# Multi-layer transformer forward pass with pooled, windowed, gated-linear and latent attention

A Trainium2 kernel in raw Bass, and a series of changes to it. Each change is traced through the code, then its result is given.

The kernel streams its weights as 1024-column units through six SBUF slots. ScalarE writes the high part of each unit, VectorE writes the low remainder, and the tensor engine multiplies high and low parts into PSUM. In the last layer's input projection, twelve feature chunks rotate through PSUM banks 0 to 3 and are evacuated into proj, counted by evac. A gate matmul on proj[0:16, 2, :] feeds a log-decay computed by VectorE and ScalarE, and GpSimd turns its running sums into per-level decay exponents for gated linear attention. The engines are ordered by explicit semaphores: split_hi_done, split_done, units_done and evac for the stream, gate_z, gate_zb, softplus_done, gate_summed and the decay counters for the gate. VectorE also counts many of its own instructions on a chain called own, and settle waits for that whole count.

## The inputs

The reference program's inputs, by name, type and shape:

~~~text
x: float32 [1, 256, 1024]
p: float32 [1, 1, 256, 256]
rel_bias: float32 [32, 8]
g_mix_pre: float32 [1, 1024]
g_mix_post: float32 [1, 1024]
g_ffn_pre: float32 [1, 1024]
g_ffn_post: float32 [1, 1024]
w_in: float32 [1, 1024, 2048]
w_pool: float32 [1, 4, 128, 128]
pool_scale: float32 [1, 512]
w_out: float32 [1, 1024, 1024]
w_up: float32 [1, 1024, 5632]
conv_w: float32 [1, 3, 2816]
conv_b: float32 [1, 2816]
w_down: float32 [1, 2816, 1024]
w_ple: float32 [1, 256, 1024]
w_ple_gate: float32 [1, 1024, 1024]
ev_w_in_2: float32 [1, 1024, 2304]
ev_conv_w_2: float32 [1, 3, 512]
ev_sinks_2: float32 [1, 8]
ev_w_out_2: float32 [1, 1024, 1024]
od_w_in_2: float32 [1, 1024, 1968]
od_gla_w_gate_2: float32 [1, 16, 256]
od_gla_b_gate_2: float32 [1, 256]
od_gla_norm_g_2: float32 [1, 128]
od_mla_q_norm_g_2: float32 [1, 256]
od_mla_w_uq_2: float32 [1, 256, 384]
od_mla_kv_norm_g_2: float32 [1, 128]
od_mla_w_ukv_2: float32 [1, 128, 768]
od_w_out_2: float32 [1, 1024, 1024]
ffn_w_gate_2: float32 [2, 1024, 2816]
ffn_w_up_2: float32 [2, 1024, 2816]
ffn_w_down_2: float32 [2, 2816, 1024]
ln_mix_g_2: float32 [2, 1024]
ln_mix_b_2: float32 [2, 1024]
ln_ffn_g_2: float32 [2, 1024]
ln_ffn_b_2: float32 [2, 1024]
~~~

## The kernel

This version passes the check below. Parts that the changes do not touch are left out, as marked.

~~~python
from contextlib import ExitStack
import math
import numpy as np
import concourse.bass as bass
from concourse import mybir
F32 = mybir.dt.float32
F32R = mybir.dt.float32r
U8 = mybir.dt.uint8
ALU = mybir.AluOpType
ACT = mybir.ActivationFunctionType
AX_X = mybir.AxisListType.X
P = 128
SEQ = 256
D = 1024
NCH = D // P
PLE = 256
HEADS, DH = 8, 64
D_FF = 2816
NFF = D_FF // P
ALPHA = 4.0 ** 0.25
RMS_EPS, LN_EPS = 1e-6, 1e-5
BUCKETS, MAX_DISTANCE = 32, 128
GLA_H, GLA_CHUNK, GLA_TAU = 4, 64, 16.0
MLA_H, MLA_QK = 4, 96
NEG = -1e30
UNIT = 1024
SLOTS = 6
U_IN = 0
U_OUT = U_IN + 16
U_FFN1 = U_OUT + 8
U_PLE = U_FFN1 + 3 * NFF
U_EV_IN = U_PLE + 10
U_EV_OUT = U_EV_IN + 18
U_FFN2 = U_EV_OUT + 8
U_OD_IN = U_FFN2 + 3 * NFF
U_MLA = U_OD_IN + 16
U_OD_OUT = U_MLA + 2
U_FFN3 = U_OD_OUT + 8
UNITS = U_FFN3 + 3 * NFF
# ... lines 40 to 46 left out
N_VEC = _at
LEVELS = (0, 1, 2, 4, 8, 16, 32, 64)
class Cursor:
    def __init__(self):
        self.n, self.turn, self.per = 0, None, 0
    def at(self, more=0):
        n = self.n + more
        return n if self.turn is None else self.turn * self.per + n
    def enter(self, turn, per):
        self.turn, self.per, self.start = turn, per, self.n
    def leave(self, turns):
        assert self.n - self.start == self.per, (self.n, self.start, self.per)
        self.n, self.turn = self.start + self.per * turns, None
class Chain:
    def __init__(self, eng, sem):
        self.eng, self.sem, self.count = eng, sem, Cursor()
    def done(self, ins):
        self.count.n += 1
        return ins.then_inc(self.sem, 1)
    def settle(self):
        self.eng.wait_ge(self.sem, self.count.at())
def build(nc, d, out):
    with ExitStack() as ctx:
        def sb(name, shape, dt=F32):
            return ctx.enter_context(nc.sbuf_tensor(name, shape, dt))
        def sem(name):
            return ctx.enter_context(nc.semaphore(name))
# ... lines 74 to 108 left out
        ps = ctx.enter_context(nc.psum_tensor("ps", [P, 8, 512], F32))
        scratch = nc.dram_tensor("bias_rows", (HEADS, 384), F32, kind="Internal")
# ... lines 111 to 143 left out
        S = {n: sem(n) for n in names}
        raw_loaded = [sem(f"raw_loaded_{s}") for s in range(SLOTS)]
        EV_IN, EV_EVEN, EV_ODD = 0, 14, 14 + 19
        x_loaded = [sem(f"x_loaded_{i}") for i in range(4)]
        POOL_CONSTS = 8
        level_bank = (0, 2, 6, 0, 2, 6, 6, 0)
        STATISTICS = (2, 2, 2, 2, 2, 2, 4, 8, 2, 2)
        def bank(b, a=0, n=512):
            return ps[:, b, a:a + n]
        def chunk(b, c):
            return ps[:, b, c * SEQ:c * SEQ + SEQ]
        def acc(c):
            return chunk(c // 2, c % 2)
        def pair(t, i):
            return t[:, 2 * i:2 * i + 2, :]
        def bank2(b):
            return ps[:, b, :].rearrange("p (c t) -> p c t", c=2)
        def vcol(name, c, n=1):
            at = VEC[name] + c
            return vec[:, at:at + n]
        def fp(ap):
            return ap.bitcast(F32)
        def over(ap, n):
            return ap.unsqueeze(1).to_broadcast([ap.shape[0], n, ap.shape[1]])
        def halves(t, m):
            v = t.rearrange("p (g r) -> p g r", r=2 * m)
            return v[:, :, 0:m], v[:, :, m:2 * m]
        def quarters(t):
            v = t.rearrange("p (a q r) -> p a q r", a=2, q=4)
            return [v[:, :, i, :] for i in range(4)]
# ... lines 174 to 201 left out
        def _(pool):
            def inverse_root(i):
                n = STATISTICS[i]
                pool.wait_ge(S["var_ready"], i + 1)
                m = pool.tensor_tensor(tok_rinv[:, 0:n], tok_var[:, 0:n], minus_half[:, 0:n], ALU.pow)
                if i == 2:
                    m.then_inc(S["pool_step"], 1)
                    pool.wait_ge(S["pool_step"], 1)
                    m = pool.tensor_copy(tok_ffn[:], tok_rinv[:, 0:2])
                if i == 3:
                    m.then_inc(S["pool_step"], 1)
                    pool.wait_ge(S["pool_step"], 2)
                    m = pool.tensor_tensor(tok_rinv[:, 0:2], tok_rinv[:, 0:2], tok_ffn[:], ALU.mult)
                m.then_inc(S["tok_rinv_ready"], 1)
# ... lines 216 to 218 left out
            pool.memset(minus_half[:], -0.5).then_inc(S["pool_const"], 1)
            pool.memset(pad_b[:, :, 0:16], 0.0).then_inc(S["pool_const"], 1)
            pool.memset(pad_c[:, :, 0:16], 0.0).then_inc(S["pool_const"], 1)
            pool.memset(u_pad[:, :, 0:16], 0.0).then_inc(S["pool_const"], 1)
            inverse_root(0)
            pool.wait_ge(S["table_copied"], 1)
            pool.dma_start(scratch.ap().rearrange("h (a b) -> h a b", a=2), table).then_inc(S["table_stored"], 16)
            pool.wait_ge(S["table_stored"], 16)
            pool.dma_start(skew[:], bass.AP(scratch, 0, [[1, P], [384, HEADS], [1, SEQ]])
                           ).then_inc(S["skew_loaded"], 16)
            pool.wait_ge(S["late_loaded"], 16 * len(late_consts))
            pool.tensor_copy(gmask[:], gmask_f).then_inc(S["pool_const"], 1)
            for i in range(1, 6):
                inverse_root(i)
            pool.memset(gk, 0.0).then_inc(S["pool_step"], 1)
            pool.wait_ge(S["gate_zb"], 1)
            pool.memset(gq[0], 0.0).then_inc(S["pool_step"], 1)
            pool.memset(gq[1], 0.0).then_inc(S["pool_step"], 1)
            pool.wait_ge(S["gate_summed"], 1)
            inverse_root_at = 2
            for i in range(1, 9):
                if i > 2:
                    pool.wait_ge(S["decay_exp"], i - 2)
                m, g = LEVELS[min(i, 7)], gdd[:, i % 2, :]
                bl, br = halves(gb, m)
                dl, dr = halves(g, m)
                ref = bl[:, :, m - 1:m].to_broadcast(list(bl.shape))
                b, dd = quarters(gb), quarters(g)
                if i < 7:
                    pool.tensor_tensor(dl, ref, bl, ALU.subtract).then_inc(S["pool_step"], 1)
                    pool.tensor_tensor(dr, br, ref, ALU.subtract).then_inc(S["decay_ready"], 1)
                elif i == 7:
                    pool.tensor_tensor(dl, ref, bl, ALU.subtract).then_inc(S["pool_step"], 1)
                    pool.tensor_copy(dr, br).then_inc(S["decay_ready"], 1)
                else:
                    pool.tensor_tensor(dd[0], b[0][:, :, 63:64].to_broadcast(list(b[0].shape)), b[0], ALU.subtract
                                       ).then_inc(S["pool_step"], 1)
                    pool.wait_ge(S["pool_step"], 5 + 8)
                    pool.tensor_tensor(dd[0], dd[0], b[1][:, :, 63:64].to_broadcast(list(b[0].shape)), ALU.add
                                       ).then_inc(S["pool_step"], 1)
                    pool.tensor_tensor(dd[1], b[1][:, :, 63:64].to_broadcast(list(b[0].shape)), b[1], ALU.subtract
                                       ).then_inc(S["pool_step"], 1)
                    pool.tensor_copy(dd[2], b[2]).then_inc(S["pool_step"], 1)
                    pool.tensor_tensor(dd[3], b[3], b[2][:, :, 63:64].to_broadcast(list(b[0].shape)), ALU.add
                                       ).then_inc(S["decay_ready"], 1)
                if i == inverse_root_at:
                    inverse_root(6)
            for i in range(7, len(STATISTICS)):
                inverse_root(i)
        @block.tensor
        def _(pe):
            unit, sq_count, hidden, head_count = Cursor(), Cursor(), Cursor(), Cursor()
            def take():
                pe.wait_ge(S["split_done"], unit.at(1))
                return unit.n % SLOTS
            def given(last):
                last.then_inc(S["units_done"], 1)
                unit.n += 1
            def three(o, wh, wl, xh, xl, start, stop, **kw):
                pe.matmul(o, wh, xh, start=start, stop=False, **kw)
                pe.matmul(o, wh, xl, start=False, stop=False, **kw)
                return pe.matmul(o, wl, xh, start=False, stop=stop, **kw)
            def first_chunks(o, p, operand):
                slots = (unit.n % SLOTS, (unit.n + 1) % SLOTS)
                for part in (((0,), (1,)) if operand == 0 else ((0, 1),)):
                    pe.wait_ge(S["split_done"], unit.at(part[-1] + 1))
                    for k in range(NCH):
                        if k % 2 == 0:
                            pe.wait_ge(S["norm_hi"], 4 * operand + k // 2 + 1)
                        w = slice(k * P, k * P + P)
                        for i in part:
                            s, dst = slots[i], (o, p)[i]
                            pe.matmul(dst, w_hi[:, s, w], op_hi[:, k, :], start=k == 0, stop=False)
                            pe.matmul(dst, w_lo[:, s, w], op_hi[:, k, :], start=False, stop=False)
                for k in range(NCH):
                    if k % 2 == 0:
                        pe.wait_ge(S["operand_ready"], 4 * operand + k // 2 + 1)
                    w = slice(k * P, k * P + P)
                    m = [pe.matmul(dst, w_hi[:, s, w], op_lo[:, k, :], start=False, stop=k == NCH - 1)
                         for dst, s in zip((o, p), slots)]
                for last in m:
                    given(last)
            def out_chunk(o):
                s = take()
                for k in range(NCH):
                    w = slice(k * P, k * P + P)
                    m = three(o, w_hi[:, s, w], w_lo[:, s, w], op_hi[:, k, :], op_lo[:, k, :], k == 0, k == NCH - 1)
                given(m)
# ... lines 307 to 345 left out
            def square_mean(b):
                def src(c):
                    if c % 4 == 0:
                        sums[0] += 1
                        pe.wait_ge(S["sq_summed"], sums[0])
                    return sq[:, c, :]
                token_means(b, [(0, 0, [lambda c=c: src(c) for c in (0, 1, 4)])])
            sums = [0]
            def spread(places):
                spreads[0] += 1
                pe.wait_ge(S["tok_rinv_ready"], spreads[0])
                for i, (col, b, at) in enumerate(places):
                    m = pe.matmul(bank(b, at, P), tok_rinv[:, col:col + 1].to_broadcast([P, P]), ident[:],
                                  start=True, stop=True)
                m.then_inc(S["spread_done"], 1)
            spreads = [0]
            def mean_square(b):
                square_mean(b)
                spread([(0, b, SEQ), (1, b, SEQ + P)])
            def feed_forward(operand, norm=False):
                def up(c):
                    out_chunk(chunk(4 + 2 * c, 0))
                    out_chunk(chunk(5 + 2 * c, 0))
                def down(c, j, first=False, last=False):
                    pe.wait_ge(S["h_ready"], j)
                    in_chunk(h_hi[:, c, :], h_lo[:, c, :], first, last)
# ... lines 372 to 401 left out
                def filler(c, half):
                    pe.wait_ge(S["mix_ready"], mixed(c))
                    in_chunk(mix_hi[:, c, :], mix_lo[:, c, :], c == order[0], c == order[-1], half=half)
# ... lines 405 to 444 left out
            def bias_tile(h):
                if h >= 4:
                    pe.wait_ge(S["bias_copied"], h - 3)
                else:
                    pe.wait_ge(S["evac"], EV_IN + 9 + h)
                pe.matmul(bank(h % 4, 0, P), flip[:], skew[:, h, P:SEQ], start=True, stop=True)
                pe.matmul(bank(h % 4, P, SEQ), flip[:], skew[:, h, :], start=True, stop=True
                          ).then_inc(S["flip_done"], 1)
            for c in range(12):
                if c >= 4:
                    pe.wait_ge(S["evac"], EV_IN + c - 3)
                if c == 0:
                    first_chunks(chunk(0, 0), chunk(1, 0), 0)
# ... lines 458 to 476 left out
            m.then_inc(S["pool_mixed"], 1)
            pe.wait_ge(S["evac"], EV_IN + 14)
            attention(
                HEADS,
# ... lines 481 to 499 left out
            for c in range(17):
                if c >= 4:
                    pe.wait_ge(S["evac"], EV_EVEN + c - 3)
                if c == 0:
                    first_chunks(chunk(0, 0), chunk(1, 0), 3)
                elif c > 1:
                    out_chunk(chunk(c % 4, 0))
            token_unit(128, op_hi, op_lo, 0, 8, True)
            pe.wait_ge(S["evac"], EV_EVEN + 19)
            attention(
                HEADS,
# ... lines 511 to 520 left out
            def level(i):
# ... lines 522 to 527 left out
                for a in range(2):
                    for t in range(2):
                        at = a * SEQ + t * P
                        if i:
                            mm = pe.matmul(bank(b + a, t * SEQ, SEQ), gk[:, i % 2, at:at + P],
                                           gq[i % 2][:, 2 * a + t, :, :], start=True, stop=True)
                            continue
                        for h in range(2):
                            r = slice(h * 64, h * 64 + 64)
                            mm = pe.matmul(bank(b + h, (2 * a + t) * P, P), proj[r, 6 + a, t * P:t * P + P],
                                           proj[r, 4 + a, t * P:t * P + P], start=True, stop=True)
                mm.then_inc(S["level_done"], 1)
            for c in range(12):
                if c >= 4:
                    pe.wait_ge(S["evac"], EV_ODD + c - 3)
                if c == 0:
                    first_chunks(chunk(0, 0), chunk(1, 0), 5)
                elif c > 1:
                    out_chunk(chunk(c % 4, 0))
                if c == 2:
                    pe.wait_ge(S["evac"], EV_ODD + 1)
                    for a in range(2):
                        m = pe.matmul(chunk(7, a), w_gate[:, a * P:a * P + P], proj[0:16, 2, :], start=True, stop=True)
                    m.then_inc(S["gate_z"], 1)
            pe.wait_ge(S["mla_sq"], 1)
            token_means(6, [(0, 1, [sq[:, 4, :], sq[:, 5, :]]), (2, 2, [sq[:, 6, :]])])
            pe.wait_ge(S["evac"], EV_ODD + 12)
            for i in range(4):
                token_unit(512, op_hi, op_lo, 2 * i, 2, i == 3)
                if i == 2:
                    pe.wait_ge(S["rinv_ready"], 1)
                    pe.wait_ge(S["gate_zb"], 1)
                level(i)
                if i == 0:
                    spread([(j, 6, j * P) for j in range(4)])
            level(4)
# ... lines 564 to 575 left out
            pe.wait_ge(S["level_kept"], 5)
            pe.wait_ge(S["evac"], EV_ODD + 14)
            for h in range(MLA_H):
                w = slice(h * P, h * P + P)
# ... lines 580 to 590 left out
            def across():
                pe.wait_ge(S["decayed"], 8)
                pe.wait_ge(S["level_kept"], 7)
                for a in range(2):
                    m = pe.matmul(bank(6, a * SEQ, SEQ), gk[:, 0, a * SEQ:a * SEQ + P], gq[0][:, 2 * a + 1, :, :],
                                  start=True, stop=True)
                m.then_inc(S["level_done"], 1)
# ... lines 598 to 607 left out
            def gla_statistic():
                pe.wait_ge(S["gla_sq"], 2)
                token_means(4, [(2 * h, 2, [sq[:, h, :]]) for h in range(GLA_H)])
# ... lines 611 to 627 left out
        def _(act):
            own = Chain(act, S["act_step"])
            unit, split, head_count, hidden = (Cursor() for _ in range(4))
            def split_hi():
                s, turn = split.n % SLOTS, split.n // SLOTS
                act.wait_ge(raw_loaded[s], 16 * turn + 16 if split.turn is None else split.turn * 16 + (16 * turn + 16))
                if split.turn is not None or split.n >= SLOTS:
                    act.wait_ge(S["units_done"], split.at(1 - SLOTS))
                act.activation(w_hi[:, s, :], raw[:, s, :], ACT.Copy).then_inc(S["split_hi_done"], 1)
                split.n += 1
            def step(ahead=True):
                if ahead:
                    split_hi()
                unit.n += 1
            def unit_done():
                act.wait_ge(S["units_done"], unit.at())
            def acc_complete(b):
                if b < 3:
                    accs[0] += 1
                    act.wait_ge(S["acc_done"], accs[0])
                else:
                    unit_done()
            accs = [0]
            def squares(i, src):
                act.activation(pair(sq, i), src, ACT.Square).then_inc(S["sq_ready"], 1)
# ... lines 653 to 665 left out
            def operand_hi_plus(shift, layer):
# ... lines 667 to 671 left out
                seen["scaled"] += 4
            def copy_out(dst, src, func=ACT.Copy, scale=1.0):
                act.activation(dst, src, func, scale=scale).then_inc(S["evac"], 1)
            def probs(g, sink=None):
                r = g % 2
# ... lines 677 to 683 left out
            def attention(n, fillers, sink=None, between={}):
                h0 = head_count.n
                for t in range(n + 2):
                    if t >= 2:
                        g = h0 + t - 2
                        act.wait_ge(S["probT_done"], g + 1)
                        if g >= 2:
                            act.wait_ge(S["heads_done"], g - 1)
                        act.activation(probT[:, g % 2, :], bank(6, 0, 384), ACT.Copy).then_inc(S["probT_copied"], 1)
                    for _ in range(fillers[t]):
                        step()
# ... lines 695 to 699 left out
            def feed_forward(convolve, late=0):
                j0 = hidden.n
                def hidden_chunk(c, j, up=True):
                    step(ahead=not skip[0])
                    skip[0] -= skip[0] > 0
                    if not convolve:
                        unit_done()
                        act.activation(gate[:, c, :], chunk(4 + 2 * c, 0), ACT.Silu).then_inc(S["gate_act"], 1)
                    step(ahead=not skip[0])
                    skip[0] -= skip[0] > 0
# ... lines 710 to 732 left out
            def layer_norm_squares():
                accs[0] += 3
                for i in range(4):
                    act.wait_ge(S["centred"], ln[0] * 4 + i + 1)
                    squares(i, pair(y, i))
                ln[0] += 1
# ... lines 739 to 753 left out
            for c in range(12):
                step()
            unit_done()
            for name, ap in late_consts:
                act.dma_start(ap, d[name]).then_inc(S["late_loaded"], 16)
            for i in range(4):
                step()
                for h in (2 * i, 2 * i + 1):
                    act.wait_ge(S["flip_done"], h + 1)
                    act.activation(bias[:, h, :], bank(h % 4, 0, 384), ACT.Copy).then_inc(S["bias_copied"], 1)
            unit_done()
            for t in range(2):
                copy_out(vtok[:, t, :], bank(4 + t), scale=tok_rinv[:, t:t + 1])
            attention(HEADS, [1, 1, 1, 0, 1, 0, 1, 0, 1, 2])
            for b in range(4):
# ... lines 769 to 771 left out
            act.wait_ge(S["late_loaded"], 16 * len(late_consts))
            act.activation(p_hi, pt[:], ACT.Copy).then_inc(S["p_hi_done"], 1)
            feed_forward(True)
            for b in range(4):
# ... lines 776 to 780 left out
            for c in range(NCH):
                step()
                unit_done()
                act.activation(sq[:, c, :], chunk(4 + (c + 1) % 4, 0), ACT.Sigmoid).then_inc(S["sig_done"], 1)
            operand_hi(x, "x_ready")
            for c in range(17):
                step()
                unit_done()
                copy_out(proj[:, c, :] if c < 16 else swa_k, chunk(c % 4, 0))
            step()
            unit_done()
            for t in range(2):
                copy_out(vtok[:, t, 0:P], bank(4 + t, 0, P))
            attention(HEADS, [1, 1, 1, 0, 1, 0, 1, 0, 1, 2], sink=lambda h: h // 2 + 4 * (h % 2))
            layer_norm_squares()
            operand_hi_plus("ln_mix_b", 0)
            feed_forward(False)
            layer_norm_squares()
            operand_hi_plus("ln_ffn_b", 0)
            def decay(i):
                act.wait_ge(S["decay_ready"], i)
                if i > 2:
                    act.wait_ge(S["decayed"], i - 2)
                act.activation(gee[:, i % 2, :], gdd[:, i % 2, :], ACT.Exp, scale=1.0 / GLA_TAU
                               ).then_inc(S["decay_exp"], 1)
            places = (2, 8, 9, 10, 11, 0, 1, 3)
            for c in range(12):
                step()
                if c < 8:
                    unit_done()
                    copy_out(proj[:, places[c], :], chunk(c % 4, 0), ACT.Silu if 1 <= c < 5 else ACT.Copy)
                if c == 4:
                    act.wait_ge(S["gate_zb"], 1)
                    own.done(act.activation(ge, gd, ACT.Abs))
                    own.settle()
                    own.done(act.activation(ge, ge, ACT.Exp, scale=-1.0))
                    own.settle()
                    act.activation(ge, ge, ACT.Ln, bias=1.0).then_inc(S["softplus_done"], 1)
                if c == 8:
                    act.wait_ge(S["evac"], EV_ODD + 8)
                    own.done(act.activation(sq[:, 4:6, :], proj[:, 0:2, :], ACT.Square))
                    act.activation(sq[:, 6, :], proj[:, 3, :], ACT.Square).then_inc(S["mla_sq"], 1)
                if c == 8:
                    decay(1)
            for i in range(2, 6):
                step()
                decay(i)
                if i == 4:
                    act.wait_ge(S["mla_normed"], 1)
                    act.activation(mix_hi[:, 4:7, :], y[:, 0:3, :], ACT.Copy).then_inc(S["mla_hi"], 1)
            unit_done()
            for t in range(2):
                copy_out(vtok[:, t, :], bank(4 + t))
            decay(6)
            decay(7)
            step()
            unit_done()
            for b in range(2):
                m = act.activation(mq[0:64, 2 * b:2 * b + 2, :], ps[0:64, b, :].rearrange("p (c t) -> p c t", c=2), ACT.Copy)
            m.then_inc(S["mla_evac"], 1)
            step()
            decay(8)
            unit_done()
            for b in range(2):
                m = act.activation(mk[0:64, 2 * b:2 * b + 2, :], ps[0:64, 2 + b, :].rearrange("p (c t) -> p c t", c=2), ACT.Copy)
            m.then_inc(S["mla_evac"], 1)
            for b in range(2):
                m = act.activation(mv[:, b, :], bank(4 + b), ACT.Copy)
            m.then_inc(S["mla_evac"], 1)
            def gla_leaves():
# ... lines 851 to 853 left out
                for a in range(2):
                    m = act.activation(gla_o[:, a, :], bank(2 + a), ACT.Copy)
                m.then_inc(S["gla_copied"], 1)
            attention(MLA_H, [0, 0, 0, 1, 1, 6], between={2: gla_leaves})
# ... lines 858 to 863 left out
        def _(dve):
# ... lines 865 to 867 left out
            def split_lo():
                s = split.n % SLOTS
                dve.wait_ge(S["split_hi_done"], split.at(1))
                dve.tensor_tensor(w_lo[:, s, :], raw[:, s, :], fp(w_hi[:, s, :]), ALU.subtract
                                  ).then_inc(S["split_done"], 1)
                split.n += 1
            def step(ahead=True):
                if ahead:
                    split_lo()
                unit.n += 1
            def unit_done():
                dve.wait_ge(S["units_done"], unit.at())
            def chained(ins):
                own.done(ins)
                own.settle()
            def acc_complete(b):
                if b < 3:
                    accs[0] += 1
                    dve.wait_ge(S["acc_done"], accs[0])
                else:
                    unit_done()
# ... lines 889 to 920 left out
            def with_lo(piece, src):
                for i in range(4):
                    piece(i)
                    if i:
                        lo_piece(i - 1, src)
                lo_piece(3, src)
            def post_norm(gain, operand=None, deferred=False):
                def leave(b):
                    for c in (2 * b, 2 * b + 1):
                        m = dve.tensor_scalar(y[:, c, :], acc(c), vcol(gain, c), None, ALU.mult)
                    return m
# ... lines 932 to 943 left out
                def piece(i):
                    chained(dve.tensor_tensor(pair(y, i), pair(y, i), r, ALU.mult))
                    dve.tensor_tensor(pair(x, i), pair(x, i), pair(y, i), ALU.add).then_inc(S["x_ready"], 1)
                def rest_of_gained(c):
                    return dve.scalar_tensor_tensor(op_lo[:, c, :], x[:, c, :], vcol(operand, c), fp(op_hi[:, c, :]),
                                                    ALU.mult, ALU.subtract)
# ... lines 950 to 981 left out
                def piece(i):
                    dve.tensor_tensor(pair(sq, i), pair(y, i), r, ALU.mult).then_inc(S["scaled"], 1)
                    scaled_n[0] += 1
                def rest(c):
                    return dve.scalar_tensor_tensor(op_lo[:, c, :], sq[:, c, :], vcol(shift, layer * 8 + c),
                                                    fp(op_hi[:, c, :]), ALU.add, ALU.subtract)
                def shifted(i):
                    for c in (2 * i, 2 * i + 1):
                        m = dve.tensor_scalar(x[:, c, :], sq[:, c, :], vcol(shift, layer * 8 + c), None, ALU.add)
                    return m
# ... lines 992 to 1001 left out
            def put_mix(c, n, src, hi_scale=None):
                hi, lo = mix_hi[:, c:c + n, :], mix_lo[:, c:c + n, :]
                chained(dve.tensor_copy(hi, src))
                dve.tensor_tensor(lo, src, fp(hi), ALU.subtract).then_inc(S["mix_ready"], n)
# ... lines 1006 to 1054 left out
                def wcol(at, j):
                    return vec[:, bass.ds(j + (VEC["conv_w"] + at), 1)] if not isinstance(j, int) else \
                        vec[:, j + VEC["conv_w"] + at:j + VEC["conv_w"] + at + 1]
# ... lines 1058 to 1111 left out
            for c in range(16):
# ... lines 1113 to 1122 left out
                if c < 12:
                    unit_done()
                    dve.tensor_tensor(u_pad[:, c, 16:] if c < 4 else proj[:, c, :], chunk(c % 4, 0), rinv[:, 0:SEQ],
                                      ALU.mult).then_inc(S["evac"], 1)
                if c == 5:
                    dve.wait_ge(S["evac"], EV_IN + 4)
                    n = 16 + SEQ
                    chained(dve.tensor_tensor(pad_b[:, :, 1:n], u_pad[:, :, 1:n], u_pad[:, :, 0:n - 1], ALU.add))
# ... lines 1131 to 1134 left out
                if c == 7:
# ... lines 1136 to 1140 left out
                    for g in range(4):
                        own.done(dve.tensor_tensor(proj[:, g, 0:16], sums[g][:, g, 16:32], invc[:, g, :], ALU.mult))
                    own.settle()
                    dve.tensor_tensor(proj[:, 0:4, 0:16], proj[:, 0:4, 0:16], u_pad[:, :, 16:32], ALU.subtract
                                      ).then_inc(S["pooled"], 1)
# ... lines 1146 to 1167 left out
            for c in range(18):
                step()
                if c == 13:
                    dve.wait_ge(S["evac"], EV_EVEN + 12)
                    z = proj[:, 4:8, :]
                    chained(dve.tensor_tensor(z, z, proj[:, 8:12, :], ALU.mult))
                if c == 14:
                    for tap in (2, 1, 0):
                        for g in range(4):
# ... lines 1177 to 1179 left out
                            else:
                                a = 2 - tap
                                m = dve.scalar_tensor_tensor(sq[:, g, a:], z[:, g, 0:SEQ - a], w, sq[:, g, a:],
                                                             ALU.mult, ALU.add)
                            own.done(m)
                        own.settle()
                if c == 15:
                    chained(dve.tensor_tensor(sq[:, 0:4, :], sq[:, 0:4, :], proj[:, 0:4, :], ALU.mult))
                if c == 16:
                    put_mix(0, 4, sq[:, 0:4, :])
            attention(HEADS, lambda h: masks[:, 1, :], DH ** -0.5, [1, 1, 1, 0, 1, 0, 1, 0, 1, 2], 2,
                      sink=lambda h: h // 2 + 4 * (h % 2))
            layer_norm("ln_mix_g", "ln_mix_b", 0)
            feed_forward(False)
            layer_norm("ln_ffn_g", "ln_ffn_b", 0)
            def decayed(i, m):
                dve.wait_ge(S["decay_exp"], i)
                if i == 1:
                    dve.wait_ge(S["pool_step"], 5)
                if i > 2:
                    dve.wait_ge(S["level_done"], i - 1)
                e = gee[:, i % 2, :]
                (ol, _), (el, _) = halves(gk[:, i % 2, :], m), halves(e, m)
                kl, _ = halves(proj[:, 6:8, :].rearrange("p a t -> p (a t)"), m)
                own.done(dve.tensor_tensor(ol, el, kl, ALU.mult))
                queries = proj[:, 4:6, :].rearrange("p a t -> p (a t)")
                for h in range(2):
                    r = slice(h * 64, h * 64 + 64)
                    if m <= 64:
                        dst = gq[i % 2][r, :, h, :].rearrange("p b (g k) -> p b g k", k=2 * m)[:, :, :, m:2 * m]
                        er, qr = (v[r, :].rearrange("p (b g k) -> p b g k", b=4, k=2 * m)[:, :, :, m:2 * m]
                                  for v in (e, queries))
                    else:
                        dst = gq[i % 2][r, :, h, :].rearrange("p (a t) k -> p a t k", t=2)[:, :, 1, :]
                        er, qr = (v[r, :].rearrange("p (a t k) -> p a t k", a=2, t=2)[:, :, 1, :] for v in (e, queries))
                    m_ = dve.tensor_tensor(dst, er, qr, ALU.mult)
                    if h == 0:
                        own.done(m_)
                m_.then_inc(S["decayed"], 1)
            def keep(i):
                dve.wait_ge(S["level_done"], i + 1)
                if i:
                    dve.wait_ge(S["level_kept"], i)
                mask = gmask[:, i, :].unsqueeze(1).unsqueeze(1).to_broadcast([P, 2, 2, P])
                into = att[:, :, :].rearrange("p h (a t k) -> p " + ("a t h k" if i else "h a t k"), a=2, t=2)
                for r in range(2):
                    m = dve.copy_predicated(into[:, r], mask,
                                            bank(level_bank[i] + r).rearrange("p (a b k) -> p a b k", a=2, b=2))
                    if r == 0:
                        own.done(m)
                m.then_inc(S["level_kept"], 1)
            lo_q, hi_q = slice(64, 96), slice(96, 128)
            cos, sin = rope[lo_q, :], rope[hi_q, :]
            turned_k = y[lo_q, 0:3, :]
            own.done(dve.memset(att, 0.0))
            for c in range(12):
                step()
                if c == 3:
                    dve.wait_ge(S["gate_z"], 1)
                    own.done(dve.tensor_scalar(gd[:, 0:SEQ], chunk(7, 0), vcol("b_gate", 0), None, ALU.add))
                    dve.tensor_scalar(gd[:, SEQ:512], chunk(7, 1), vcol("b_gate", 1), None, ALU.add
                                      ).then_inc(S["gate_zb"], 1)
                if c >= 8:
                    if c == 8:
                        dve.wait_ge(S["evac"], EV_ODD + 8)
                    unit_done()
                    dve.tensor_scalar(proj[:, c - 4, :], chunk(c % 4, 0), 0.125 if c < 10 else 1.0, None, ALU.mult
                                      ).then_inc(S["evac"], 1)
                if c == 5:
                    own.done(dve.tensor_tensor(turned_k[:, 0, :], proj[lo_q, 2, :], cos, ALU.mult))
                    chained(dve.tensor_tensor(turned_k[:, 1, :], proj[hi_q, 2, :], sin, ALU.mult))
                    chained(dve.tensor_tensor(turned_k[:, 2, :], turned_k[:, 0, :], turned_k[:, 1, :], ALU.add))
                    own.done(dve.tensor_copy(mk[lo_q, :, :], over(turned_k[:, 2, :], 4)))
                if c == 6:
                    dve.wait_ge(S["softplus_done"], 1)
                    chained(dve.scalar_tensor_tensor(gd, gd, 0.0, ge, ALU.min, ALU.subtract))
                    own.done(dve.tensor_tensor_scan(gb[:, 0:SEQ], scan0[:], gd[:, 0:SEQ], 0.0, ALU.mult, ALU.add))
                    dve.tensor_tensor_scan(gb[:, SEQ:512], scan0[:], gd[:, SEQ:512], 0.0, ALU.mult, ALU.add
                                           ).then_inc(S["gate_summed"], 1)
            hand_statistic(6, RMS_EPS)
            dve.wait_ge(S["evac"], EV_ODD + 12)
            for i in range(1, 7):
                if i < 5:
                    step()
                decayed(i, LEVELS[i])
                if i > 1:
                    keep(i - 2)
                if i == 2:
                    dve.wait_ge(S["spread_done"], stats.n)
                    dve.tensor_copy(rinv[:], bank(6)).then_inc(S["rinv_ready"], 1)
                    dve.wait_ge(S["rinv_ready"], 1)
                    for j in range(2):
                        own.done(dve.scalar_tensor_tensor(y[:, j, :], proj[:, j, :], vcol("q_g", j), rinv[:, 0:SEQ],
                                                          ALU.mult, ALU.mult))
                    dve.scalar_tensor_tensor(y[:, 2, :], proj[:, 3, :], vcol("kv_g", 0), rinv[:, SEQ:512],
# ... lines 1275 to 1281 left out
            keep(5)
            turned = sq[lo_q, 4:8, :]
            unit_done()
            for b in range(2):
                own.done(dve.tensor_tensor(mq[lo_q, 2 * b:2 * b + 2, :],
                                           ps[lo_q, b, :].rearrange("p (c t) -> p c t", c=2), over(cos, 2), ALU.mult))
                own.done(dve.tensor_tensor(turned[:, 2 * b:2 * b + 2, :],
                                           ps[hi_q, b, :].rearrange("p (c t) -> p c t", c=2), over(sin, 2), ALU.mult))
            own.settle()
            dve.tensor_tensor(mq[lo_q, :, :], mq[lo_q, :, :], turned, ALU.add).then_inc(S["rope_done"], 1)
            step()
            keep(6)
            decayed(8, 128)
            keep(7)
            def keep_across():
                dve.wait_ge(S["level_done"], 9)
                dve.tensor_copy(cross[:, :, :].rearrange("p h (a k) -> p a h k", a=2),
                                bank(6).rearrange("p (a h k) -> p a h k", a=2, h=2)).then_inc(S["cross_kept"], 1)
            def gla_norm_and_gate():
                dve.wait_ge(S["spread_done"], stats.n)
                dve.wait_ge(S["gla_copied"], 1)
                for a in range(2):
                    o, gr = gla_o[:, a, :], proj[:, 8 + 2 * a:10 + 2 * a, :].rearrange("p c t -> p (c t)")
                    chained(dve.scalar_tensor_tensor(o, o, vcol("gla_g", 0), bank(4 + a), ALU.mult, ALU.mult))
                    chained(dve.tensor_tensor(o, o, gr, ALU.mult))
                    put_mix(2 * a, 2, o.rearrange("p (c t) -> p c t", c=2))
            attention(MLA_H, lambda h: masks[:, 0, :], MLA_QK ** -0.5, [0, 0, 0, 1, 1, 6], 1,
# ... lines 1309 to 1312 left out
            assert unit.n == UNITS and split.n == UNITS, (unit.n, split.n)
def units_of(w, per_chunk):
    k, n = w.shape
    t = w.reshape(k // P, P, n // P, P)
    if per_chunk == "out":
        return t.transpose(2, 1, 0, 3).reshape(n // P, P, k)
    return t.transpose(0, 1, 2, 3).reshape(k // P, P, n)
def token_units(w):
    k, n = w.shape
    per = UNIT // n
    return w.reshape(k // P // per, per, P, n).transpose(0, 2, 1, 3).reshape(-1, P, UNIT)
def feed_forward_units(w_gate, w_up, w_down):
    g, u, dn = units_of(w_gate, "out"), units_of(w_up, "out"), units_of(w_down, "in")
    order = [g[0], u[0], g[1], u[1]]
    for j in range(2, NFF):
        order += [dn[j - 2], g[j], u[j]]
    return np.stack(order + [dn[NFF - 2], dn[NFF - 1]])
def stream_of(i):
    zero = lambda k, n: np.zeros((k, n), np.float32)
    w = i["w_in"][0]
    parts = [units_of(w[:, 0:1536], "out"), token_units(w[:, 1536:]), units_of(i["w_out"][0], "in"),
             feed_forward_units(i["w_up"][0][:, :D_FF], i["w_up"][0][:, D_FF:], i["w_down"][0]),
             units_of(i["w_ple"][0], "in"), units_of(i["w_ple_gate"][0], "out")]
    pairs = np.concatenate([np.arange(h * 64, h * 64 + 64) for c in range(4) for h in (c, 4 + c)])
    w = i["ev_w_in_2"][0]
    parts += [units_of(np.concatenate([w[:, 0:1536], w[:, 1536:2048][:, pairs], w[:, 2048:2176]], 1), "out"),
              token_units(w[:, 2176:]),
              units_of(i["ev_w_out_2"][0][np.concatenate([np.arange(512), 512 + pairs])], "in"),
              feed_forward_units(i["ffn_w_gate_2"][0], i["ffn_w_up_2"][0], i["ffn_w_down_2"][0])]
    w = i["od_w_in_2"][0]
    gq, gk, gv, low, gr, cq, ckv, kr = np.split(w, np.cumsum([256, 256, 512, 16, 512, 256, 128])[:7], axis=1)
    turned = lambda t: np.concatenate([t[:, 16:], t[:, :16]], 1)
    misc = np.concatenate([low, zero(D, 48), kr, turned(kr)], 1)
    parts += [units_of(np.concatenate([misc, gr, cq, ckv, gq, gk], 1), "out"), token_units(gv)]
    uq, ukv = i["od_mla_w_uq_2"][0], i["od_mla_w_ukv_2"][0]
    q = [np.concatenate([uq[:, h * 96:h * 96 + 96], turned(uq[:, h * 96 + 64:h * 96 + 96])], 1) for h in range(MLA_H)]
    q = np.concatenate(q, 1)
    kk = [np.concatenate([ukv[:, h * 192:h * 192 + 64], zero(P, 64)], 1) for h in range(MLA_H)]
    vv = [ukv[:, h * 192 + 64:h * 192 + 192] for h in range(MLA_H)]
    parts += [np.concatenate([q[:P], q[P:]], 1)[None], np.concatenate(kk + vv, 1)[None],
              units_of(np.roll(i["od_w_out_2"][0], -512, axis=0), "in"),
              feed_forward_units(i["ffn_w_gate_2"][1], i["ffn_w_up_2"][1], i["ffn_w_down_2"][1])]
    return np.ascontiguousarray(np.concatenate(parts, 0))
def columns(v):
    return v.reshape(-1, P).T
def vectors_of(i):
    gla = i["od_gla_norm_g_2"][0]
    parts = [columns(i[n][0]) for n in ("g_mix_pre", "g_mix_post", "g_ffn_pre", "g_ffn_post", "pool_scale")]
    parts += [columns(i["conv_w"][0].reshape(-1)), columns(i["conv_b"][0]), columns(i["ev_conv_w_2"][0].reshape(-1))]
    parts += [columns(i[n].reshape(-1)) for n in ("ln_mix_g_2", "ln_mix_b_2", "ln_ffn_g_2", "ln_ffn_b_2",
                                                  "od_gla_b_gate_2", "od_gla_norm_g_2", "od_mla_q_norm_g_2",
                                                  "od_mla_kv_norm_g_2")]
    parts.append(np.tile(i["ev_sinks_2"].reshape(1, 8), (P, 1)))
    return np.ascontiguousarray(np.concatenate(parts, 1))
def constants():
    dist = 255 - np.arange(384)
# ... lines 1369 to 1377 left out
    diag = np.where(tok[:, None] >= tok, 0.0, NEG)
    causal = np.concatenate([diag, np.zeros((P, P)), diag], 1)
    window = np.concatenate([diag, np.where(tok[:, None] < tok, 0.0, NEG), diag], 1)
    invc = np.stack([1.0 / np.minimum(np.arange(16) + 1, 2 ** (g + 1)) for g in range(4)])
    s, t = tok[:, None], tok[None, :]
# ... lines 1383 to 1386 left out
    rope = np.zeros((P, SEQ))
    rope[64:96] = np.concatenate([cos, cos])
    rope[96:128] = np.concatenate([-sin, sin])
    return {"strip": strip.reshape(BUCKETS + 1, 2, 192), "flip": np.eye(P)[::-1], "ident": np.eye(P),
            "invc": np.tile(invc[None], (P, 1, 1)), "masks": np.stack([causal, window], 1), "rope": rope,
            "gmask": np.stack(gmask, 1),
            "scan0": np.tile(((np.arange(SEQ) % GLA_CHUNK) != 0)[None], (P, 1))}
def features(v):
    return np.ascontiguousarray(v.T.reshape(-1, P, SEQ).transpose(1, 0, 2))
# ... lines 1396 to 1405 left out
def kernel(**inputs):
# ... lines 1407 to 1410 left out
    d = {n: nc.dram_tensor(f"in_{n}", a.shape, mybir.dt.from_np(a.dtype), kind="ExternalInput").ap()
         for n, a in arrays.items()}
    out = nc.dram_tensor("result", (P, NCH, SEQ), F32, kind="ExternalOutput").ap()
# ... lines 1414 to 1418 left out
~~~

## The check

Each version is built for the chip and then run in the instruction-level simulator with its race detector on. The run must end, and the outputs must be finite and agree with the reference within bounds. A version can fail by a data race (a PSUM bank conflict among them), a semaphore race, a deadlock, NaN or inf, wrong values, a read of memory that it has not written, or a refusal by the build. The simulator fills memory that was never written with NaN and refuses most reads of bytes that still belong to an earlier tile.

## Change 1, to the kernel above

This one passes the check and is taken as given; some later changes start from it.

~~~diff
--- before.py
+++ after.py
@@ -544,8 +544,8 @@
                     first_chunks(chunk(0, 0), chunk(1, 0), 5)
                 elif c > 1:
                     out_chunk(chunk(c % 4, 0))
-                if c == 2:
-                    pe.wait_ge(S["evac"], EV_ODD + 1)
+                if c == 5:
+                    pe.wait_ge(S["evac"], EV_ODD + 5)
                     for a in range(2):
                         m = pe.matmul(chunk(7, a), w_gate[:, a * P:a * P + P], proj[0:16, 2, :], start=True, stop=True)
                     m.then_inc(S["gate_z"], 1)
@@ -820,7 +820,7 @@
                     act.wait_ge(S["evac"], EV_ODD + 8)
                     own.done(act.activation(sq[:, 4:6, :], proj[:, 0:2, :], ACT.Square))
                     act.activation(sq[:, 6, :], proj[:, 3, :], ACT.Square).then_inc(S["mla_sq"], 1)
-                if c == 8:
+                if c == 9:
                     decay(1)
             for i in range(2, 6):
                 step()
~~~

## Change 2, to the kernel above

~~~diff
--- before.py
+++ after.py
@@ -1230,11 +1230,12 @@
                 m.then_inc(S["level_kept"], 1)
             lo_q, hi_q = slice(64, 96), slice(96, 128)
             cos, sin = rope[lo_q, :], rope[hi_q, :]
-            turned_k = y[lo_q, 0:3, :]
+            turned_k = y[lo_q, 4:7, :]
             own.done(dve.memset(att, 0.0))
+            own.done(dve.memset(gq[0], 0.0))
             for c in range(12):
                 step()
-                if c == 3:
+                if c == 6:
                     dve.wait_ge(S["gate_z"], 1)
                     own.done(dve.tensor_scalar(gd[:, 0:SEQ], chunk(7, 0), vcol("b_gate", 0), None, ALU.add))
                     dve.tensor_scalar(gd[:, SEQ:512], chunk(7, 1), vcol("b_gate", 1), None, ALU.add
~~~

VectorE's gate_zb step moves from c == 3 to c == 6, turned_k moves to y[lo_q, 4:7, :], and VectorE also clears gq[0]. Two things are to be checked: whether the turned_k products at c == 5 are ordered after copy_out into proj[:, 2, :], and whether VectorE's step() calls through c == 6 can finish while ScalarE waits on gate_zb at c == 4.

The turned_k products at c == 5 read proj[:, 2, :], which ScalarE's copy_out writes at c == 0, since places[0] is 2. VectorE's step() at c == 5 waits on split_hi_done for the split that ScalarE issues in its own c == 5, five iterations after that copy. ScalarE's queue is strict FIFO by the Trainium skill (PSUM — Partial Sum Buffer), so the read would be ordered, provided that step() returns.

ScalarE calls step() at c == 0 to 4, brings evac to EV_ODD + 5, and stops at `act.wait_ge(S["gate_zb"], 1)`. The only increment of gate_zb is on VectorE's second tensor_scalar, now under `if c == 6:`. gate_z is not what is missing: the tensor engine raises it at c == 2.

Each engine splits one unit per step(). VectorE follows ScalarE through c == 4, and at c == 5 `dve.wait_ge(S["split_hi_done"], split.at(1))` asks for ScalarE's next split. ScalarE makes it only after gate_zb, and VectorE raises gate_zb only after that split. GpSimd waits on gate_zb too, and evac stays at EV_ODD + 5. The circle is closed: a deadlock.

Verdict: it deadlocks.

Result: the version deadlocked.

~~~text
DeadlockException: Deadlock detected!
simulate(): machine quiescent with 34 timeline(s) still parked — deadlock:
  core 0 I-174: parked on SemWait { wait: SyncWait { sync_type: semaphore, id: 146, ant_name: Some("gate_zb"), wait_mode: sem_ge_imm, wait_value: Some(1), wait_reg: None }, receive_overhead_ns: 35 }
  core 0 I-175: parked on DeviceAcquire { device: Engine { engine: Pool, component: WAIT_STAGE }, role: OTHER, parts: DeviceParts { mask: 65535, mode: 0 } }
  core 0 I-177: parked on DeviceAcquire { device: Engine { engine: Pool, component: WAIT_STAGE }, role: OTHER, parts: DeviceParts { mask: 65535, mode: 0 } }
  core 0 I-178: parked on DeviceAcquire { device: Engine { engine: Pool, component: WAIT_STAGE }, role: OTHER, parts: DeviceParts { mask: 65535, mode: 0 } }
[cut]
~~~

## Change 3, on top of change 1

~~~diff
--- before.py
+++ after.py
@@ -808,8 +808,8 @@
                 step()
                 if c < 8:
                     unit_done()
-                    copy_out(proj[:, places[c], :], chunk(c % 4, 0), ACT.Silu if 1 <= c < 5 else ACT.Copy)
-                if c == 4:
+                    copy_out(proj[:, places[c], :], chunk(c % 4, 0), ACT.Silu if c < 4 else ACT.Copy)
+                if c == 6:
                     act.wait_ge(S["gate_zb"], 1)
                     own.done(act.activation(ge, gd, ACT.Abs))
                     own.settle()
@@ -1234,7 +1234,7 @@
             own.done(dve.memset(att, 0.0))
             for c in range(12):
                 step()
-                if c == 3:
+                if c == 6:
                     dve.wait_ge(S["gate_z"], 1)
                     own.done(dve.tensor_scalar(gd[:, 0:SEQ], chunk(7, 0), vcol("b_gate", 0), None, ALU.add))
                     dve.tensor_scalar(gd[:, SEQ:512], chunk(7, 1), vcol("b_gate", 1), None, ALU.add
@@ -1245,7 +1245,7 @@
                     unit_done()
                     dve.tensor_scalar(proj[:, c - 4, :], chunk(c % 4, 0), 0.125 if c < 10 else 1.0, None, ALU.mult
                                       ).then_inc(S["evac"], 1)
-                if c == 5:
+                if c == 7:
                     own.done(dve.tensor_tensor(turned_k[:, 0, :], proj[lo_q, 2, :], cos, ALU.mult))
                     chained(dve.tensor_tensor(turned_k[:, 1, :], proj[hi_q, 2, :], sin, ALU.mult))
                     chained(dve.tensor_tensor(turned_k[:, 2, :], turned_k[:, 0, :], turned_k[:, 1, :], ALU.add))
~~~

ScalarE applies Silu to c < 4 and waits on gate_zb at c == 6, while VectorE's gate_zb step moves to c == 6 and its turned_k work to c == 7. Two things are to be checked: whether the waits on gate_zb and softplus_done at c == 6 can both be met, and whether Silu falls on exactly the gr chunks under places and stream_of.

ScalarE at c == 6 splits, copies, then waits on gate_zb. VectorE's step() at c == 6 needs only the split ahead of that wait. gate_z is raised by the tensor engine at c == 5, once ScalarE's copies c == 0 to 4 have brought evac to EV_ODD + 5. VectorE then raises gate_zb, and its wait on softplus_done stands lower in the same iteration. ScalarE raises softplus_done from gd alone, so both waits are met.

`np.concatenate([misc, gr, cq, ckv, gq, gk], 1)` has 128 columns of misc and then 512 of gr: misc is chunk 0 and gr is chunks 1 to 4. places is (2, 8, 9, 10, 11, 0, 1, 3), which agrees with that order. `ACT.Silu if c < 4 else ACT.Copy` does not: it puts Silu on chunk 0, in proj[:, 2, :], and a plain copy on chunk 4, in proj[:, 11, :].

The gate matmuls then read Silu(low) from proj[0:16, 2, :], and turned_k is built from Silu of kr and its turned half. gla_norm_and_gate multiplies o by proj[:, 11, :] without its Silu. Every access is still ordered, so the run ends with wrong values.

Verdict: it gives wrong values.

Result: the version gave wrong values.

~~~text
output 0 (1, 256, 1024): relative error 3.724e-01 (under 2e-2 is asked for); farthest at (0, 42, 444): 0.4611181318759918 for 3.1727817058563232
~~~

## Change 4, on top of change 1

~~~diff
--- before.py
+++ after.py
@@ -803,13 +803,13 @@
                     act.wait_ge(S["decayed"], i - 2)
                 act.activation(gee[:, i % 2, :], gdd[:, i % 2, :], ACT.Exp, scale=1.0 / GLA_TAU
                                ).then_inc(S["decay_exp"], 1)
-            places = (2, 8, 9, 10, 11, 0, 1, 3)
+            places = (8, 9, 10, 11, 2, 0, 1, 3)
             for c in range(12):
                 step()
                 if c < 8:
                     unit_done()
-                    copy_out(proj[:, places[c], :], chunk(c % 4, 0), ACT.Silu if 1 <= c < 5 else ACT.Copy)
-                if c == 4:
+                    copy_out(proj[:, places[c], :], chunk(c % 4, 0), ACT.Silu if c < 4 else ACT.Copy)
+                if c == 6:
                     act.wait_ge(S["gate_zb"], 1)
                     own.done(act.activation(ge, gd, ACT.Abs))
                     own.settle()
@@ -1234,7 +1234,7 @@
             own.done(dve.memset(att, 0.0))
             for c in range(12):
                 step()
-                if c == 3:
+                if c == 6:
                     dve.wait_ge(S["gate_z"], 1)
                     own.done(dve.tensor_scalar(gd[:, 0:SEQ], chunk(7, 0), vcol("b_gate", 0), None, ALU.add))
                     dve.tensor_scalar(gd[:, SEQ:512], chunk(7, 1), vcol("b_gate", 1), None, ALU.add
@@ -1245,12 +1245,12 @@
                     unit_done()
                     dve.tensor_scalar(proj[:, c - 4, :], chunk(c % 4, 0), 0.125 if c < 10 else 1.0, None, ALU.mult
                                       ).then_inc(S["evac"], 1)
-                if c == 5:
+                if c == 7:
                     own.done(dve.tensor_tensor(turned_k[:, 0, :], proj[lo_q, 2, :], cos, ALU.mult))
                     chained(dve.tensor_tensor(turned_k[:, 1, :], proj[hi_q, 2, :], sin, ALU.mult))
                     chained(dve.tensor_tensor(turned_k[:, 2, :], turned_k[:, 0, :], turned_k[:, 1, :], ALU.add))
                     own.done(dve.tensor_copy(mk[lo_q, :, :], over(turned_k[:, 2, :], 4)))
-                if c == 6:
+                if c == 8:
                     dve.wait_ge(S["softplus_done"], 1)
                     chained(dve.scalar_tensor_tensor(gd, gd, 0.0, ge, ALU.min, ALU.subtract))
                     own.done(dve.tensor_tensor_scan(gb[:, 0:SEQ], scan0[:], gd[:, 0:SEQ], 0.0, ALU.mult, ALU.add))
@@ -1343,7 +1343,7 @@
     gq, gk, gv, low, gr, cq, ckv, kr = np.split(w, np.cumsum([256, 256, 512, 16, 512, 256, 128])[:7], axis=1)
     turned = lambda t: np.concatenate([t[:, 16:], t[:, :16]], 1)
     misc = np.concatenate([low, zero(D, 48), kr, turned(kr)], 1)
-    parts += [units_of(np.concatenate([misc, gr, cq, ckv, gq, gk], 1), "out"), token_units(gv)]
+    parts += [units_of(np.concatenate([gr, misc, cq, ckv, gq, gk], 1), "out"), token_units(gv)]
     uq, ukv = i["od_mla_w_uq_2"][0], i["od_mla_w_ukv_2"][0]
     q = [np.concatenate([uq[:, h * 96:h * 96 + 96], turned(uq[:, h * 96 + 64:h * 96 + 96])], 1) for h in range(MLA_H)]
     q = np.concatenate(q, 1)
~~~

The gr chunks are placed ahead of misc in places and stream_of, and the gate_zb, turned_k and softplus steps move later to match. Two things are to be checked: whether the waits on gate_zb, softplus_done and evac between ScalarE and VectorE can all be met from c == 6 to c == 9, and whether the wait for EV_ODD + 5 covers the write of proj[:, 2, :].

ScalarE at c == 6 splits, copies, then waits on gate_zb. VectorE's step() at c == 6 needs only the split ahead of that wait, and its splits by then cover the six units taken through c == 5. There the tensor engine raises gate_z, after ScalarE's five copies c == 0 to 4. gate_zb follows, then softplus_done from gd alone. VectorE's c == 8 waits for EV_ODD + 8, ScalarE's copy at c == 7, and for softplus_done. Its gate_summed lets GpSimd raise decay_ready, which decay(1) needs at c == 9. None of these waits needs anything issued behind it.

`np.concatenate([gr, misc, cq, ckv, gq, gk], 1)` makes chunks 0 to 3 gr and chunk 4 misc. places sends them to proj 8 to 11 with Silu and to proj[:, 2, :] with Copy. In this loop VectorE adds to evac only after EV_ODD + 8, so the first eight increments are ScalarE's, and the fifth is the write of proj[:, 2, :]. The gate matmuls wait for it, and turned_k at c == 7 follows gate_z, hence the same write.

Verdict: it passes the check.

Result: the version passed the check.
